# A change to a kernel

A Trainium2 kernel in Tile. Each change is traced through the code before it is run; then its result is given, and at the end why.

## The inputs

From the reference program:

~~~python
D_MODEL = 1024
BATCH = 1
SEQ = 256
DEPTH = 2
GRID_W = 64
CTX_LEN = 256
WIN_H = 8
WIN_W = 16
HD_A = 64
H_A = D_MODEL // 2 // HD_A
H_B = 4
DV_B = D_MODEL // 2 // H_B
DK_B = DV_B // 2
MLSTM_CHUNK = 64
HD_C = 128
H_C = D_MODEL // HD_C
KV_C = max(H_C // 4, 1)
Q_BLOCK = 128
ROPE_THETA = 10000.0
N_EXPERTS = 16
N_GROUPS = 4
EXP_PER_GROUP = N_EXPERTS // N_GROUPS
TOP_K = 2
D_FF_EXPERT = D_MODEL // 2
N_EVEN = (DEPTH + 1) // 2
N_ODD = DEPTH // 2
D_MIX = H_A * HD_A + H_B * DV_B
SIZES_EVEN = (H_A * HD_A, H_A * HD_A, H_A * HD_A,
              H_B * DK_B, H_B * DK_B, H_B * DV_B, H_B * DV_B, 4 * H_B)
D_IN_EVEN = sum(SIZES_EVEN)
SIZES_ODD = (H_C * HD_C, KV_C * HD_C, KV_C * HD_C)
D_IN_ODD = sum(SIZES_ODD)
EPS = 1e-6
NEG_BIG = -1e30
kernel_name = "hybrid_natten_mlstm_gqa_moe_prefix"
_drawn_inputs = setup_inputs
def setup_inputs(seed: int = 0) -> dict:
    key = jax.random.key(seed)
    ks = jax.random.split(key, 32)
    D = D_MODEL
    def nrm(k, shape, scale):
        return jax.random.normal(k, shape, jnp.float32) * scale
    i_b = nrm(ks[13], (N_EVEN, 2, H_B), 0.1)
    f_b = 3.0 + 3.0 * jax.random.uniform(ks[14], (N_EVEN, 2, H_B), jnp.float32)
    mlstm_gate_b = jnp.stack([i_b[:, 0], f_b[:, 0], i_b[:, 1], f_b[:, 1]], axis=1).reshape(N_EVEN, 4 * H_B)
    return {
        "x": nrm(ks[0], (BATCH, SEQ, D), 1.0),
        "c": nrm(ks[1], (BATCH, D), 1.0),
        "ctx": nrm(ks[2], (BATCH, CTX_LEN, D), 1.0),
        "c_ctx": nrm(ks[3], (D,), 1.0),
        "ada_w": nrm(ks[4], (DEPTH, D, 6 * D), 0.5 * D ** -0.5),
        "ada_b": nrm(ks[5], (DEPTH, 6 * D), 0.02),
        "norm_mix_g": 1.0 + nrm(ks[6], (DEPTH, D), 0.05),
        "norm_ffn_g": 1.0 + nrm(ks[7], (DEPTH, D), 0.05),
        "even_w_in": nrm(ks[8], (N_EVEN, D, D_IN_EVEN), D ** -0.5),
        "even_w_out": nrm(ks[9], (N_EVEN, D_MIX, D), D_MIX ** -0.5),
        "na_q_norm_g": 1.0 + nrm(ks[10], (N_EVEN, HD_A), 0.05),
        "na_k_norm_g": 1.0 + nrm(ks[11], (N_EVEN, HD_A), 0.05),
        "na_rpb": nrm(ks[12], (N_EVEN, H_A, 2 * WIN_H - 1, 2 * WIN_W - 1), 0.02),
        "mlstm_gate_b": mlstm_gate_b,
        "mlstm_norm_g": 1.0 + nrm(ks[15], (N_EVEN, H_B * DV_B), 0.05),
        "odd_w_in": nrm(ks[16], (N_ODD, D, D_IN_ODD), D ** -0.5),
        "odd_w_out": nrm(ks[17], (N_ODD, H_C * HD_C, D), (H_C * HD_C) ** -0.5),
        "gqa_q_norm_g": 1.0 + nrm(ks[18], (N_ODD, HD_C), 0.05),
        "gqa_k_norm_g": 1.0 + nrm(ks[19], (N_ODD, HD_C), 0.05),
        "router_w": nrm(ks[20], (D, N_EXPERTS), D ** -0.5),
        "router_b": nrm(ks[21], (N_EXPERTS,), 0.01),
        "exp_w1": nrm(ks[22], (DEPTH, N_EXPERTS, D, D_FF_EXPERT), D ** -0.5),
        "exp_w3": nrm(ks[23], (DEPTH, N_EXPERTS, D, D_FF_EXPERT), D ** -0.5),
        "exp_w2": nrm(ks[24], (DEPTH, N_EXPERTS, D_FF_EXPERT, D), D_FF_EXPERT ** -0.5),
    }
def setup_inputs(seed=0):
    import zlib
    import numpy as np
    out = dict(_drawn_inputs(seed))
    spreads = {}
    factors = {'na_q_norm_g': 8.0,
     'na_k_norm_g': 8.0,
     'na_rpb': 31.159,
     'mlstm_norm_g': 3.077,
     'gqa_q_norm_g': 8.0,
     'gqa_k_norm_g': 8.0}
    for name, (base, spread) in spreads.items():
        noise = np.random.default_rng([zlib.crc32(name.encode()), seed]).standard_normal(out[name].shape)
        drawn = base * np.exp(spread * noise) if base else spread * noise
        out[name] = __import__('jax').numpy.asarray(drawn.astype(out[name].dtype))
    for name, factor in factors.items():
        out[name] = (out[name] * factor).astype(out[name].dtype)
    return out
~~~

## The kernel

This version passes the check below. Parts that the changes do not touch are left out, as marked.

~~~python
import math
from contextlib import ExitStack
import concourse.bass as bass
import concourse.tile as tile
from concourse import mybir
F32 = mybir.dt.float32
F32R = mybir.dt.float32r
I32 = mybir.dt.int32
AF = mybir.ActivationFunctionType
OP = mybir.AluOpType
AX = mybir.AxisListType
PSUM = bass.MemoryType.PSUM
DRAM = bass.MemoryType.DRAM
P = 128
D = 1024
J = D // P
L = 256
S = 256
T = L + S
NB = T // P
# ... lines 21 to 23 left out
NE = 16
F = 512
EPS = 1e-6
NEG = -1e30
CAP, HALF = 128, 64
FAR = -3000.0
SMALL = (("c", (J, 2)), ("ada_b", (2, 6, J)), ("norm_mix", (2, J)), ("norm_ffn", (2, J)), ("na_q", (1,)), ("na_k", (1,)),
         ("mng", (H_B,)), ("gate_b", (1,)), ("rw", (J, 32)), ("rb", (NE,)), ("gqa", (2,)))
SMALLS = sum(math.prod(d) for _, d in SMALL)
CLR = 2
TA = 4
EARLY = [6,0,0,0,5,0,0,0]
BGA = [2]*4
BGM = [[0,1,0,1]]*4
RING3 = 4
# ... lines 39 to 45 stand in the diff
A1C=[2,1]*4
BGP=0
BGQ=0
PRE=2
YS=1
ADP=[0]*8
RINGX=1
PIN=1
# ... lines 54 to 76 left out
def _model(tc, nc, ctx, A, out, dbg):
    V, SC, PE, GP, SY = nc.vector, nc.scalar, nc.tensor, nc.gpsimd, nc.sync
    const = ctx.enter_context(tc.tile_pool(name="const", bufs=1, reuse_waits="tile"))
# ... lines 80 to 82 left out
    PB = {"a": 2, "t": 2, "o": 2, "pj": 1, "ad": 1}
    def pt_(shape, tag, dt=F32):
        return psum.tile(shape, dt, tag=tag, name=tag, bufs=PB[tag])
    def wt_(shape, tag, dt=F32):
        pool = cur["late"] if tag in cur.get("lt", ()) else cur["wk"]
        return pool.tile(shape, dt, tag=tag, name=tag, bufs=cur["wb"].get(tag, 1))
# ... lines 89 to 98 left out
    def slot_pool():
        rings.append(rings.pop(0))
# ... lines 101 to 104 left out
    def wtile(src, a, c, pool=None, t=None):
# ... lines 106 to 108 left out
        pin(SY.dma_start(t, src))
# ... lines 110 to 117 left out
    small, at_ = {}, 0
# ... lines 119 to 124 left out
        small[name] = t
# ... lines 126 to 128 left out
    slots = const.tile([P, P], F32, name="slots")
    GP.iota(slots, pattern=[[1, P]], base=0, channel_multiplier=0, allow_small_or_imprecise_dtypes=True)
    pidx = const.tile([P, 1], F32, name="pidx")
    GP.iota(pidx, pattern=[[0, 1]], base=0, channel_multiplier=1, allow_small_or_imprecise_dtypes=True)
    ident = const.tile([P, P], F32, name="ident")
    V.tensor_scalar(ident, jp, 0.0, None, op0=OP.is_equal)
    ones = const.tile([P, P], F32, name="ones")
# ... lines 136 to 140 left out
    V.tensor_scalar(home, pidx, float(T), None, op0=OP.add)
# ... lines 142 to 145 left out
    V.tensor_scalar(tri, jp, 0.0, None, op0=OP.is_gt)
    maskf = const.tile([P, P], F32, name="maskf")
    V.tensor_scalar(maskf, jp, 0.0, NEG, op0=OP.is_lt, op1=OP.mult)
    maskb = const.tile([P, P], F32, name="maskb")
    V.tensor_scalar(maskb, jp, 0.0, NEG, op0=OP.is_gt, op1=OP.mult)
# ... lines 151 to 156 left out
        x = const.tile(shape, F32, tag="nx%d" % math.prod(shape[1:]), name="nx", bufs=2)
        t = const.tile(shape, F32, tag="nt%d" % math.prod(shape[1:]), name="nt", bufs=2)
        V.tensor_scalar(x, src, mul, EPS, op0=OP.mult, op1=OP.add)
        V.tensor_scalar(dst.bitcast(I32), x.bitcast(I32), -0.5, float(0x5F3759DF), op0=OP.mult, op1=OP.add)
        for _ in range(3):
# ... lines 162 to 179 left out
    def square_sum(quads, j, tag, held=None):
        sq = wt_([P, T], tag)
        SC.activation(sq, XT[:, j, :], AF.Square)
        todo = {j: sq}
        if held is not None:
            held[j] = sq
            todo = dict(held) if len(held) == 4 else {}
# ... lines 187 to 189 left out
    def side_by_side(products):
        first = None
        for out, q, lhsT, rhs, start, stop in reversed(list(products)):
            with tc.issue_after(first.ins) if first else ExitStack():
                done = PE.matmul(out[32 * q:32 * q + 32, :], lhsT=lhsT, rhs=rhs, start=start, stop=stop)
            first = first or done
    def rstd_of(quads):
        n, nb = T, NB
# ... lines 198 to 206 left out
    def ada_tiles(l, g, pool=None):
        src = A["ada_w"][l].rearrange("(j p) c -> p j c", p=P)
        for k in range(J):
            yield wtile(src[:, k:k + 1, g * 2048:(g + 1) * 2048], 1, 2048, pool)
    def ada_group(l, g, tag="ad", tiles=None):
        ps = pt_([P, 512], tag)
# ... lines 213 to 217 left out
        pt = turned(ps, 512, "pj")
        for v in range(2):
            src = pt.rearrange("p jj (v h r) -> p v h jj r", v=2, h=2)[:, v, :, :, 0:2]
# ... lines 221 to 228 left out
    def splitw(w, eng=V):
        a, b = w.shape[1:] if len(w.shape) == 3 else (1, w.shape[1])
        both = []
# ... lines 232 to 260 left out
        PE.matmul(lp, lhsT=ones, rhs=prod, start=True, stop=True)
        V.tensor_reduce(lgb, lp.rearrange("p (m j e) -> p m e j", m=nm, j=J), axis=AX.X, op=OP.add)
        yield brow, lgb
    def moe_front(l, lat0, A2, pool):
        n0 = lat0 * L
        n, nm = T - n0, 2 - lat0
        nb = n // P
# ... lines 268 to 292 left out
        def finish(rt, put_row, brow, lgb):
# ... lines 294 to 307 left out
            R = lambda name, k=NE: rt.tile([P, nb, k], F32, name=name)
# ... lines 309 to 319 left out
            rank, gs, grank = R("rank"), R("gs", 4), R("grank", 4)
            msk, pos, wts = R("msk"), R("pos"), R("wts")
# ... lines 322 to 350 left out
    def extra_blocks(rt, msk, n, cap, tag, more=0):
        nb, nx = n // P, 2 * n // cap
        cn = pt_([P, NE], tag)
        for b in range(nb):
            PE.matmul(cn, lhsT=ones, rhs=msk[:, b, :], start=(b == 0), stop=(b == nb - 1))
        ext, inc, le = (rt.tile([P, NE], F32, name="ext"), rt.tile([P, NE], F32, name="inc"),
                        rt.tile([P, nx, NE], F32, name="le"))
        V.tensor_scalar(ext, cn, float(cap), None, op0=OP.is_gt)
        for k in range(2, n // cap):
            V.scalar_tensor_tensor(ext, cn, float(k * cap), ext, op0=OP.is_gt, op1=OP.add)
        V.tensor_tensor_scan(inc, ones[:, 0:NE], ext, 0.0, op0=OP.mult, op1=OP.add)
        V.tensor_tensor(le, inc[:, None, :].to_broadcast([P, nx, NE]), slots[:, 0:nx, None].to_broadcast([P, nx, NE]),
                        op=OP.is_le)
        lst = rt.tile([P, 3, nx], F32, name="lst")
        V.tensor_reduce(lst[:, 0, :], le, axis=AX.X, op=OP.add)
        V.tensor_tensor(le, le, ext[:, None, :].to_broadcast([P, nx, NE]), op=OP.mult)
        V.tensor_reduce(lst[:, 1, :], le, axis=AX.X, op=OP.add)
        V.tensor_tensor(lst[:, 2, :], slots[:, 0:nx], lst[:, 1, :], op=OP.subtract)
        V.tensor_scalar(lst[:, 2, :], lst[:, 2, :], 1.0, float(cap), op0=OP.add, op1=OP.mult)
        V.tensor_scalar(lst[:, 0, :], lst[:, 0, :], float(NE - 1), None, op0=OP.min)
        ctl = rt.tile([1, nx + 1 + more], I32, name="ctl")
        V.tensor_copy(ctl[:, 0:nx], lst[0:1, 0, :])
        V.tensor_copy(ctl[:, nx:nx + 1], inc[0:1, NE - 1:NE])
        return lst, ctl, nx
# ... lines 375 to 383 left out
        w1, w3, w2 = experts(l)
# ... lines 385 to 392 left out
    def moe_rows(finish, shift, rows, yacc, fst, st, rt, ahead1, tiles, pull):
        yr = None
        n, nb = T, NB
        w1, w3, w2 = experts(0)
        halves = {}
        def put_row(b, i, tp, r, shift):
            if i == 0:
                halves[b] = wt_([P, D], "xg")
            half = halves_of(halves[b], i)
# ... lines 402 to 407 left out
        pos, wts, msk = finish(rt, put_row, *shift)
# ... lines 409 to 442 left out
        def one_hot(pcol, gp=False):
            oh = wt_([P, P], "oh", F32R)
# ... lines 445 to 471 left out
        def x_turn(e):
            XH[e], XL[e] = wt_([P, J, P], "xh", F32R), wt_([P, J, P], "xl", F32R)
            for i in range(2):
                xt = pt_([P, 4, P], "a")
# ... lines 476 to 481 left out
                done = V.tensor_tensor(XL[e][:, s], xt, XH[e][:, s].bitcast(F32), op=OP.subtract)
            return done
        def up(e):
            H13[e] = []
            for _ in range(2):
                h_ = pt_([P, F], "o")
                H13[e].append(h_)
                for kk in range(4):
                    hi, lo = part()
                    for i in range(2):
                        k = 2 * kk + i
                        PE.matmul(h_, lhsT=XH[e][:, k, :], rhs=hi[:, i, :], start=(k == 0), stop=False)
                        PE.matmul(h_, lhsT=XH[e][:, k, :], rhs=lo[:, i, :], start=False, stop=False)
                        PE.matmul(h_, lhsT=XL[e][:, k, :], rhs=hi[:, i, :], start=False, stop=(k == J - 1))
# ... lines 496 to 499 left out
        def a_turn(e):
            at = pt_([P, 4, P], "pj")
            for k in range(4):
                PE.transpose(at[:, k, :], AC[e][:, k * P:(k + 1) * P], ident)
            AH[e], AL[e] = wt_([P, 4, P], "ah", F32R), wt_([P, 4, P], "al", F32R)
            SC.copy(AH[e], at)
            V.tensor_tensor(AL[e], at, AH[e].bitcast(F32), op=OP.subtract)
        def down_(e):
# ... lines 508 to 516 left out
            if e < NE - DIRECT:
                ys = wt_([P, D], "ys")
# ... lines 519 to 536 left out
        lst, ctl, nx = extra_blocks(rt, msk, n, CAP, "t")
        for _ in range(PRE):
            ahead.append(next(source))
        todo = nc.values_load(ctl[0:1, nx:nx + 1], min_val=0, max_val=nx)
        est = ExitStack()
        fb = est.enter_context(tc.tile_pool(name="fb0", bufs=1, reuse_waits="tile"))
        with tc.For_i(0, todo, 1) as it:
            e = nc.values_load(ctl[0:1, bass.ds(it, 1)], min_val=0, max_val=NE - 1)
            off = fb.tile([P, 1], F32, name="off")
            V.tensor_copy(off, lst[:, 2, bass.ds(it, 1)])
            px = fb.tile([P, nb], F32, name="px")
# ... lines 548 to 555 left out
            back = wt_([P, T], "y")
            way_back(ohs, back)
            xs = wt_([P, J, P], "xh")
            for i in range(2):
                xt = pt_([P, 4, P], "a")
# ... lines 561 to 564 left out
            for wsrc in (w1, w3):
                src = wsrc[bass.ds(e, 1)].rearrange("o p j f -> p (o j) f")
# ... lines 567 to 574 left out
            ac = wt_([P, F], "ac")
# ... lines 576 to 582 left out
            src = w2[bass.ds(e, 1)].rearrange("o p j d -> p (o j) d")
# ... lines 584 to 590 left out
            ys = wt_([P, D], "ys")
# ... lines 592 to 605 left out
        for e in range(NE + 1):
            if e < NE:
                up(e)
            if e + 1 < NE:
                x_turn(e + 1)
            if e == NE - 1:
                backs = wt_([P, 2, T], "xg", F32R)
                for d in range(NE - DIRECT, NE):
                    BACK[d] = wt_([P, T], "y", F32R) if d < NE - 2 else backs[:, NE - 1 - d, :]
                    way_back([one_hot(pos[:, b, d:d + 1]) for b in range(nb)], BACK[d])
            if e == NE:
                tiles = iter(list(tiles))
                ahead1(AH1)
                yr = [wslot().rearrange("p (a c) -> p a c", a=2) for _ in range(2)]
# ... lines 620 to 623 left out
            next(dn, None)
            if e < NE:
                gated(e)
            next(dn, None)
            next(dn, None)
            if e < NE:
                a_turn(e)
            next(dn, None)
            next(dn, None)
# ... lines 633 to 635 left out
        def put_back(j, es, first, last):
            for e in es:
                for y in Y[e]:
                    PE.matmul(acc[j], lhsT=y[:, j * P:(j + 1) * P], rhs=BACK[e], start=first, stop=last and y is Y[e][1],
                              skip_group_check=True)
                    first = False
        def sums(j):
            for b in range(nb):
                PE.matmul(acc[j][:, b * P:(b + 1) * P], lhsT=yr[b // 2][:, b % 2, j * P:(j + 1) * P], rhs=ident,
                          start=False, stop=b == nb - 1, skip_group_check=True)
        quads, held = pt_([P, T], "ad"), {}
        tags = ("a", "a", "o", "o", "pj", "t", "t", "a")
        for j0, j1 in ((0, 6), (6, 8)):
            for j in range(j0, j1):
                acc[j] = pt_([P, T], tags[j])
                put_back(j, range(NE - DIRECT, NE - 1), True, False)
            for j in range(j0, j1):
                put_back(j, (NE - 1,), False, False)
# ... lines 654 to 658 left out
    def moe_chip(finish, shift, fst, rt, rowp):
        n, nb = S, S // P
        w1, w3, w2 = experts(1)
        r_hi = rowp.tile([P, nb, D], F32R, name="r_hi")
        r_lo = rowp.tile([P, nb, D], F32R, name="r_lo")
        def put_row(b, i, tp, r, shift):
            t = wt_([P, F], "ac").rearrange("p (k q) -> p k q", k=J)
            hi, lo = halves_of(r_hi[:, b], i), halves_of(r_lo[:, b], i)
            V.scalar_tensor_tensor(t, tp, r, shift, op0=OP.mult, op1=OP.add)
            SC.copy(hi, t)
            GP.tensor_tensor(lo, t, hi.bitcast(F32), op=OP.subtract)
        pos, wts, msk = finish(rt, put_row, *shift)
        fst.close()
        fb = fst.enter_context(tc.tile_pool(name="fb1", bufs=1, reuse_waits="tile"))
        if RING4:
            ring4 = fst.enter_context(tc.tile_pool(name="ring4", bufs=RING4, reuse_waits="tile"))
            rings.extend([ring4] * RING4)
# ... lines 676 to 700 stand in the diff
                        for r in (r_hi, r_lo):
                            PE.matmul(xt[:, jj], lhsT=r[:, b, j * P:(j + 1) * P], rhs=oh[:, b],
                                      start=(b == 0 and r is r_hi), stop=(b == nb - 1 and r is r_lo))
                SC.copy(x[:, nj * q:nj * q + nj], xt)
                yield
        def up(hs, xs, load):
            for half in range(2):
                ws = [load(), load()]
                for h, x in zip(hs, xs):
                    for i in range(4):
                        k = 4 * half + i
# ... lines 712 to 717 stand in the diff
            a = ac[64:128].rearrange("p (k q) -> p k q", k=4)
            SC.activation(a, chunks(h[0:64]), AF.Silu)
            V.tensor_tensor(a, a, chunks(h[64:128]), op=OP.mult)
            return ac
        def a_turn(ac):
            at = pt_([P, 4, HALF], "ad")
            for k in range(4):
                PE.transpose(at[:, k, :], ac[64:128, k * P:(k + 1) * P], ident[64:128, 64:128])
            a = wt_([P, 4, HALF], "at")
            SC.copy(a, at)
            return a
        def row_of(w, i):
            return w[i][:, 0, :] if isinstance(w, list) else w[:, i, :]
        def down_pair(both, load, shared):
            y = [pt_([P, 512], "o") for _ in range(2)]
            ws = {(q, i): load() for q in range(2) for i in range(2 - shared)}
            for q, c in [(q, c) for c in range(2) for q in range(2)]:
                ws.setdefault((q, 1), ws[q, 0])
                for k in (2 * q, 2 * q + 1):
# ... lines 737 to 742 stand in the diff
            for q in range(2):
                w = load()
                for k in (2 * q, 2 * q + 1):
                    for c in range(2):
                        PE.matmul(y[64 * c:64 * c + 64, :], lhsT=a[:, k, :], rhs=w[:, k % 2, c * 512:(c + 1) * 512],
                                  start=(k == 0), stop=(k == 3))
            return y
        def weighted(ys, we):
            yh, yl = (wt_([P, D], t, F32R) for t in ("yh", "yl"))
            for c, y in enumerate(ys):
                s = slice(c * 512, (c + 1) * 512)
                SC.activation(yh[:, s], y, AF.Copy, scale=we)
                V.scalar_tensor_tensor(yl[:, s], y, we, yh[:, s].bitcast(F32), op0=OP.mult, op1=OP.subtract)
            return yh, yl
        def put_back(yh, yl, backs, last):
            for j in range(J):
                for y in (yh, yl):
                    if len(backs) == 1:
                        l, back = y[:, j * P:(j + 1) * P], backs[0]
                    else:
                        l, back = y[:, j % 4 * P:(j % 4 + 1) * P], backs[j // 4]
                    PE.matmul(acc[j // 2][:, j % 2, :], lhsT=l, rhs=back, start=False, stop=last and y is yl,
                              skip_group_check=True)
# ... lines 766 to 786 stand in the diff
        early.extend(wtile(*src) if i not in (XS, YT) else None for i, src in enumerate(srcs))
        if XS < 12:
# ... lines 789 to 862 stand in the diff
                px = fb.tile([P, nb, 1], F32, name="px")
                V.tensor_copy(px, pos[:, :, bass.ds(e, 1)])
# ... lines 865 to 880 stand in the diff
                V.tensor_copy(we, wp[:, S:S + 1])
                back = wt_([P, 2, S], "back")
                for c in range(2):
                    V.tensor_scalar(back[:, c, :], wp[:, 0:S], pslot[:, 1 + c:2 + c], None, op0=OP.is_equal)
                s1, s3, s2 = (w[bass.ds(e, 1)].rearrange("o p j f -> p (o j) f") for w in (w1, w3, w2))
                ex = [w[bass.ds(e, 1)].rearrange("o p j f -> p (o j) f") for w in (w1, w3, w2)]
                srcs = [(w[:, 4 * q:4 * q + 4, :], 4, F) for q in range(2) for w in ex[0:2]]
# ... lines 888 to 894 stand in the diff
                for j in range(J):
                    o = pt_([P, S], "a")
# ... lines 897 to 926 stand in the diff
            w, y = load(), pt_([P, 256], "o")
            for k in range(4):
                for i in range(2):
                    PE.matmul(y[64 * i:64 * i + 64, :], lhsT=ats[0][:, k, :], rhs=w[:, k, 256 * i:256 * i + 256],
                              start=(k == 0), stop=(k == 3))
            s = slice(256 * c, 256 * c + 256)
            SC.activation(yh[:, s], y, AF.Copy, scale=we)
            V.scalar_tensor_tensor(yl[:, s], y, we, yh[:, s].bitcast(F32), op0=OP.mult, op1=OP.subtract)
# ... lines 935 to 945 left out
    zp = m0.enter_context(tc.tile_pool(name="zp", bufs=1, reuse_waits="tile"))
    qz = [zp.tile([P, 2, T], F32, tag="qz", name="qz", bufs=5) for _ in range(4)]
    oa_hi, oa_lo = {}, {}
    mqz = [zp.tile([P, T], F32, tag="mqz", name="mqz", bufs=H_B) for _ in range(H_B)]
    mo = [zp.tile([P, T], F32, tag="mo", name="mo", bufs=H_B) for _ in range(H_B)]
    wk = m0.enter_context(tc.tile_pool(name="wk", bufs=2, reuse_waits="tile"))
    cur.update(wk=wk, wb={"hi": 2, "lo": 2, "y": 3, "p": 3, "mx": 4, "sm": 4, "rd": 4, "rn": 2})
    rstd = token_rstd()
    for _ in ada_group(0, 0):
        pass
    qsel = const.tile([P, 2], F32, name="qsel")
    V.tensor_scalar(qsel, hsel[:, 0:2], small["na_q"], HD_A ** -0.5, op0=OP.mult, op1=OP.mult)
    msel = const.tile([P, 2], F32, name="msel")
    V.tensor_scalar(msel, hsel[:, 0:2], DK_B ** -0.5, None, op0=OP.mult)
    mng, gbias = small["mng"], small["gate_b"]
    A1, B1 = affine(0, 0, "mix")
    mst = ExitStack()
    mp = mst.enter_context(tc.tile_pool(name="mp", bufs=1, reuse_waits="tile"))
    mk = mp.tile([P, 2, T], F32, name="mk")
    mv = mp.tile([P, NB, H_B, DV_B + 1], F32, name="mv")
    cols = mp.tile([P, 3, NB, 64], F32, name="cols")
# ... lines 967 to 975 left out
    for j in range(J):
        if j == 1:
            parts.append(splitw(w[:, :, P:256]))
        y = wt_([P, T], "y")
        for m, eng in enumerate((V, GP)):
# ... lines 981 to 984 left out
        V.tensor_tensor(h_lo[j], y, h_hi[j].bitcast(F32), op=OP.subtract)
# ... lines 986 to 992 left out
    def mm3(ps, hi, lo, xhi, xlo, first, last, flip=False):
        f = (lambda a, b, **k: PE.matmul(ps, lhsT=b, rhs=a, **k)) if flip else (lambda a, b, **k: PE.matmul(ps, lhsT=a, rhs=b, **k))
        f(hi, xhi, start=first, stop=False)
        f(lo, xhi, start=False, stop=False)
        f(hi, xlo, start=False, stop=last)
    first = [pt_([P, T], t) for t in ("pj", "o")]
    for k in range(J):
        for ps, (hi, lo) in zip(first, parts):
# ... lines 1001 to 1003 left out
        ps = pt_([P, T], tag)
# ... lines 1005 to 1008 left out
        ps = [pt_([P, 512], t) for t in ("pj", "o", "a", "o")]
# ... lines 1010 to 1027 left out
        for _ in range(n):
# ... lines 1029 to 1049 left out
        side_by_side((quads, m, hsel, sq, True, True) for m, sq in enumerate(sqs))
# ... lines 1051 to 1063 left out
    def attention(pr):
        nb_ = ap.tile([P, 2, 6, 64], F32, tag="nab", name="nab", bufs=2)
        SY.dma_start(nb_, A["nabias"][:, 2 * pr:2 * pr + 2])
        for lat in range(2):
# ... lines 1068 to 1097 left out
            if not lat:
                both = zp.tile([P, 2, T], F32R, tag="qz", name="oa", bufs=5)
# ... lines 1100 to 1109 left out
    def gates():
# ... lines 1111 to 1115 left out
        for r in range(2):
            src = wg.rearrange("p j (r fi x) -> p j r fi x", r=2, fi=2)[:, :, r]
# ... lines 1118 to 1120 left out
        ps = pt_([P, T], "pj")
        for k in range(J):
            mm3(ps, ghi[:, k, :], glo[:, k, :], h_hi[k], h_lo[k], k == 0, k == J - 1)
        V.tensor_scalar(gz, ps, gbias, None, op0=OP.add)
# ... lines 1125 to 1129 left out
        V.tensor_scalar(b_, a_, 1.0, None, op0=OP.add)
        V.tensor_scalar(c_, b_, -1.0, None, op0=OP.add)
        V.tensor_tensor(c_, a_, c_, op=OP.subtract)
        SC.activation(a_, b_, AF.Ln)
        V.reciprocal(b_, b_)
        V.tensor_tensor(c_, c_, b_, op=OP.mult)
        V.tensor_tensor(a_, a_, c_, op=OP.add)
# ... lines 1137 to 1146 left out
        V.tensor_tensor_scan(fc, one, lf, 0.0, op0=OP.mult, op1=OP.add)
# ... lines 1148 to 1181 left out
        V.tensor_scalar(jp, ones, dep, 0.0, op0=OP.mult, op1=OP.mult)
# ... lines 1183 to 1188 left out
    for pr in range(4):
# ... lines 1190 to 1193 left out
        for _ in range(2):
            next(filler, None)
            bg(BGA[pr])
    for _ in filler:
# ... lines 1198 to 1216 left out
        pr = h // 2
# ... lines 1218 to 1274 left out
        V.tensor_tensor(t, tp, mo[h], op=OP.mult)
# ... lines 1276 to 1278 left out
        V.tensor_tensor(om_lo[h], t, om_hi[h].bitcast(F32), op=OP.subtract)
# ... lines 1280 to 1326 left out
    for j, _ in enumerate(parts_[6]):
# ... lines 1328 to 1331 left out
        for _ in range(EARLY[j]):
# ... lines 1333 to 1335 left out
    rt = st.enter_context(tc.tile_pool(name="rt0", bufs=1, reuse_waits="tile"))
    wk = st.enter_context(tc.tile_pool(name="ew0", bufs=2, reuse_waits="tile"))
    cur.update(wk=wk, wb={"y": 1, "xg": 4, "xh": XHB, "xl": XHB, "ys": YSB, "hi": HLB, "lo": HLB, "oh": 4, "ah": 2, "al": 2, "ac": ACB, "idx": 6, "we": 6},
               lt=("ys", "ah", "al", "ac", "oh", "idx", "we"))
# ... lines 1340 to 1352 left out
    wk = m1.enter_context(tc.tile_pool(name="wk1", bufs=2, reuse_waits="tile"))
    cur.update(wk=wk, lt=(), wb={"hi": 2, "lo": 2, "x": XB, "y": 2, "sq": SQB, "p": PBUF, "mx": 4, "sm": 4, "pT": 2})
# ... lines 1355 to 1386 left out
        ps = pt_([P, n], tag)
# ... lines 1388 to 1391 left out
        V.tensor_scalar(dst, ps, g, None, op0=OP.mult)
# ... lines 1393 to 1398 left out
        PE.matmul(rp, lhsT=rot, rhs=d, start=True, stop=True)
# ... lines 1400 to 1402 left out
        V.tensor_tensor(d, d, t, op=OP.add)
    def heads(todo, tags, other=iter(())):
# ... lines 1405 to 1413 left out
        back = None
        for i, h in enumerate(todo):
# ... lines 1416 to 1422 left out
            back = sq, dst, t0, at_[h]
# ... lines 1424 to 1435 left out
        ps = [pt_([P, 256], t) for t in ("pj", "o", "ad", "o")]
        for half in range(2):
# ... lines 1438 to 1445 left out
    def attend(h):
        kv = h // (H_C // KV_C)
        pT = wt_([P, NB, S], "pT")
        for b in range(2):
# ... lines 1450 to 1460 left out
            for c in range(NB):
                PE.transpose(tp[:, c, :], p[:, c * P:(c + 1) * P], ident)
            (SC.copy if b else V.tensor_copy)(pT[:, :, b * P:(b + 1) * P], tp)
        o = pt_([P, S], "o")
        for c in range(NB):
            PE.matmul(o, lhsT=v1[:, c, kv * P:(kv + 1) * P], rhs=pT[:, c, :], start=(c == 0), stop=(c == NB - 1))
        o_hi[h] = c1.tile([P, S], F32R, tag="q1", name="o_hi", bufs=H_C)
        SC.copy(o_hi[h], o)
        V.tensor_tensor(o_lo[:, h, :], o, o_hi[h].bitcast(F32), op=OP.subtract)
    w_out1 = A["odd_w_out"][0].rearrange("(j p) c -> p j c", p=P)
    def out_half1(k0):
        for c in range(2):
            w = wtile(w_out1[:, k0:k0 + 4, c * 512:(c + 1) * 512], 4, 512)
            for m in range(4):
                hi, lo = splitw(w[:, :, m * P:(m + 1) * P])
                ps = pt_([P, S], ("pj", "o")[m % 2] if k0 else "pj")
# ... lines 1477 to 1479 left out
                yield
    ada = ada_group(1, 1, A1T, ada_tiles(1, 1, ring2))
    other = normed(0)
    front = heads((0, 1, 2, 3, 8, 9), ("t", "pj"), other)
    next(front)
    rstd = rstd_of(quads)
    for _ in normed(1):
        pass
    for i, _ in enumerate(front):
        bg(A1A[i])
    for m in range(KV_C):
        bc = pt_([P, T], "t")
        spread(bc, lambda b: rk1[:, m, b:b + 1].to_broadcast([P, P]), NB)
        V.tensor_tensor(k1[:, m, :], k1[:, m, :], bc, op=OP.mult)
    values()
    qs = heads((4, 5, 6, 7), ("pj",))
    next(qs)
    for h in range(4):
        attend(h)
        next(qs)
        bg(A1B[h])
    for _ in qs:
# ... lines 1502 to 1507 left out
    for h in range(4, H_C):
        attend(h)
        for i in range(2):
            next(filler)
# ... lines 1512 to 1515 left out
    A2, B2 = affine(1, 3, "ffn")
    *_, shift = moe_shift(1, 1, frp, "pj", B2)
    step, finish = moe_front(1, 1, A2, frp)
    with tc.issue_after(last_exp["q"].ins):
        SC.activation(nothing, ones[:, 0:1], AF.Sigmoid)
    for j, _ in enumerate(out_half1(4)):
        step(j)
    m1.close()
# ... lines 1524 to 1534 stand in the diff
    zero = wt_([P, P], "row")
    GP.memset(zero, 0.0)
    moe_chip(finish, shift, fst, rt, wk)
    fst.close()
    st.close()
def layout(inputs):
    import numpy as np
    a = {k: np.asarray(v) for k, v in inputs.items()}
# ... lines 1543 to 1545 left out
    r["xT"] = np.ascontiguousarray(np.concatenate([a["ctx"][0], a["x"][0]], axis=0).T)
# ... lines 1547 to 1551 left out
    r["smalls"] = np.ascontiguousarray(np.concatenate([
        np.stack([rows(a["c_ctx"]), rows(a["c"][0])], axis=2).reshape(P, -1),
# ... lines 1554 to 1556 left out
        np.broadcast_to(a["router_b"], (P, NE)), a["gqa_q_norm_g"][0][:, None], a["gqa_k_norm_g"][0][:, None]], axis=1))
# ... lines 1558 to 1561 left out
    rpb = np.concatenate([a["na_rpb"][0], np.full((H_A, 15, 1), NEG, np.float32)], axis=2)
# ... lines 1563 to 1569 left out
    t = np.arange(S)
    ang = np.concatenate([(t // 64).astype(f32)[:, None] * inv, (t % 64).astype(f32)[:, None] * inv], axis=1)
    r["rope"] = np.ascontiguousarray(np.stack([np.repeat(np.cos(ang).T, 2, axis=0), np.repeat(np.sin(ang).T, 2, axis=0)], axis=1))
# ... lines 1573 to 1577 left out
def kernel(**inputs):
# ... lines 1579 to 1581 left out
    from concourse import mybir as _mybir
    from concourse.bass_utils import run_bass_kernel_spmd as _run
# ... lines 1584 to 1588 left out
    out = nc.dram_tensor("out_0_dram", (D, S), F32, kind="ExternalOutput").ap()
# ... lines 1590 to 1593 left out
~~~

## The check

Each version is built for the chip and then run in the instruction-level simulator with its race detector on. The run must end, and the outputs must be finite and agree with the reference within bounds. A version can fail by a data race, a semaphore race, a deadlock, NaN or inf, wrong values, a read of memory that it has not written, or a refusal by the build. The simulator fills memory that was never written with NaN and refuses most reads of bytes that still belong to an earlier tile. Tile gives a tile its slot at its first write; tiles of one tag take their slots in the order in which the code first writes them, while other ready work may be reordered; a deadlock over slots is found when the kernel is built.

## Change 1, to the kernel above

~~~diff
--- before.py
+++ after.py
@@ -39,7 +39,6 @@
 DIRECT = 2
 LOOPAT=1
 LOOK1=4
-SHP=12
 A1T='a'
 A1A=[2,2,2,2,1,0]
 A1B=[0]*4
@@ -676,25 +675,27 @@
         acc = [pt_([P, 2, S], t) for t in ("a", "a", "t", "t")]
         for t in acc:
             PE.matmul(t, lhsT=zero, rhs=zero[:, None, :].to_broadcast([P, 4, P]), start=True, stop=False, skip_group_check=True)
-        LAST = NE - 1
-        SHARED = SHP
-        XTRA = SHARED + 1
-        PAIRS = [(2 * i, 2 * i + 1) for i in range(8)] + [(NE,)]
+        QUART = HALF // 2
+        FIX, MED = 2, 5
+        DYN = NE - FIX
+        SMALL0 = FIX + 2 + MED - 1
+        LANES = SMALL0 + DYN - 1 - MED + 1
+        LAST = LANES - 1
+        GROUPS = [(2 * i, 2 * i + 1) for i in range(LAST // 2)] + [(LAST,)]
         OH, X = {}, {}
-        def expert_of(p):
-            return 0 if p in (SHARED, XTRA) else LAST - p if p < SHARED else NE + 1 - p
-        def pick(ps, cols):
-            oh = wt_([P, nb, 4, HALF], "oh", F32R)[:, :, 0:len(ps)]
-            V.tensor_tensor(oh, slots[:, None, None, 0:HALF].to_broadcast([P, nb, len(ps), HALF]),
-                            cols.to_broadcast([P, nb, len(ps), HALF]), op=OP.is_equal)
-            x = wt_([P, J, 4, HALF], "x")[:, :, 0:len(ps)]
+        def pick(ps, cols, width=HALF):
+            m = len(ps)
+            oh = wt_([P, nb, 4 * HALF], "oh", F32R)[:, :, 0:m * width].rearrange("p b (l r) -> p b l r", r=width)
+            V.tensor_tensor(oh, slots[:, None, None, 0:width].to_broadcast([P, nb, m, width]),
+                            cols.to_broadcast([P, nb, m, width]), op=OP.is_equal)
+            x = wt_([P, J, 4 * HALF], "x")[:, :, 0:m * width]
             for i, p in enumerate(ps):
-                OH[p], X[p] = (oh, i), x[:, :, i, :]
-            yield from picked(oh, x, len(ps))
-        def picked(oh, x, ne):
-            nj = 8 // ne
+                OH[p], X[p] = (oh, i), x[:, :, i * width:(i + 1) * width]
+            yield from picked(oh.rearrange("p b l r -> p b (l r)"), x, m * width)
+        def picked(oh, x, cols):
+            nj = 1 << (512 // cols).bit_length() - 1
             for q in range(J // nj):
-                xt = pt_([P, nj, ne, HALF], "pj")
+                xt = pt_([P, nj, cols], "pj")
                 for jj in range(nj):
                     j = nj * q + jj
                     for b in range(nb):
@@ -712,6 +713,13 @@
                         for c in range(2):
                             PE.matmul(h[64 * c:64 * c + 64, :], lhsT=x[:, k, :], rhs=ws[c][:, i, :],
                                       start=(k == 0), stop=(k == J - 1))
+        def up_small(h, xs, load):
+            for half in range(2):
+                ws = [[load(), load()] for _ in xs]
+                for i in range(4):
+                    k = 4 * half + i
+                    side_by_side((h, 2 * c + e, xs[e][:, k, :], ws[e][c][:, i, :], k == 0, k == J - 1)
+                                 for e in range(2) for c in range(2))
         def gated(h):
             ac = wt_([P, F], "ac")
             chunks = lambda t: t.rearrange("p (q k) -> p k q", k=4)
@@ -737,6 +745,14 @@
                     for i, a in enumerate(both):
                         PE.matmul(y[c][64 * i:64 * i + 64, :], lhsT=a[:, k, :], rhs=row_of(ws[q, i], k % 2)[:, c * 512:(c + 1) * 512],
                                   start=(k == 0), stop=(k == 3))
+            return y
+        def down_small(a, load):
+            y = pt_([P, 512], "o")
+            for q in range(2):
+                ws = [load() for _ in range(2)]
+                for k in (2 * q, 2 * q + 1):
+                    side_by_side((y, 2 * c + e, a[:, k, QUART * e:QUART * (e + 1)], ws[e][:, k % 2, c * 512:(c + 1) * 512],
+                                  k == 0, k == 3) for e in range(2) for c in range(2))
             return y
         def down_one(a, load):
             y = pt_([P, 512], "o")
@@ -766,21 +782,20 @@
         def pass_tiles():
             ex = {}
             def of(w, p):
-                if p < 4:
-                    return w[expert_of(p)]
-                return w[bass.ds(ex[p], 1)].rearrange("o p j f -> p (o j) f")
-            for es in PAIRS:
-                es = [e for e in es if e != XTRA]
+                return w[p] if p < FIX else w[bass.ds(ex[p], 1)].rearrange("o p j f -> p (o j) f")
+            for es in GROUPS:
+                es = [e for e in es if e != FIX + 1]
                 for e in es:
-                    if e > 3:
-                        c = nx + 1 + expert_of(e)
-                        ex[e] = nc.values_load(ctl[0:1, c:c + 1], engines=[mybir.EngineType.SP], min_val=0, max_val=LAST)
-                    for q in range(2):
-                        for w in (w1, w3):
-                            yield of(w, e)[:, 4 * q:4 * q + 4, :], 4, F
+                    if e >= FIX:
+                        c = nx + 1 + e
+                        ex[e] = nc.values_load(ctl[0:1, c:c + 1], engines=[mybir.EngineType.SP], min_val=0, max_val=NE - 1)
+                small = SMALL0 <= es[0] < LAST
+                for e, q in [(e, q) for q in range(2) for e in es] if small else [(e, q) for e in es for q in range(2)]:
+                    for w in (w1, w3):
+                        yield of(w, e)[:, 4 * q:4 * q + 4, :], 4, F
                 for q in range(2):
                     for e in es:
-                        yield (of(w2, e)[:, 2 * q:2 * q + 2, :], 2, D) if e < NE else (of(w2, e)[:, :, q * 512:(q + 1) * 512], 4, 512)
+                        yield (of(w2, e)[:, 2 * q:2 * q + 2, :], 2, D) if e < LAST else (of(w2, e)[:, :, q * 512:(q + 1) * 512], 4, 512)
         tiles, early = pass_tiles(), []
         load = lambda: early.pop(0) if early else wtile(*next(tiles))
         srcs = [next(tiles) for _ in range(12)]
@@ -789,74 +804,112 @@
             early[XS] = wtile(*srcs[XS], t=wt_([P, 2048], "x"))
         if YT < 12:
             early[YT] = [wtile(srcs[YT][0][:, i:i + 1], 1, D, t=wt_([P, D], t)) for i, t in enumerate(("yh", "yl"))]
-        first = pick(range(4), pos[:, :, 12:16][:, :, ::-1, None])
+        first = pick(range(FIX), pos[:, :, 0:FIX, None])
         for _ in first:
             pass
-        lst, ctl, nx = extra_blocks(rt, msk, n, HALF, "ad", NE + 1)
         R = lambda name, *k: rt.tile([P, *k], F32, name=name)
-        taken, xe, fl = R("taken", 1), R("xe", 1), R("fl", NE + 1)
-        own, other = R("own", NE), R("other", NE)
-        V.tensor_scalar(taken, lst[:, 0, 0:1], LAST - 3.5, None, op0=OP.is_lt)
-        V.tensor_tensor(xe, lst[:, 0, 0:1], taken, op=OP.mult)
-        V.tensor_scalar(own, slots[:, 0:NE], xe, None, op0=OP.is_equal)
-        V.tensor_scalar(other, slots[:, 0:NE], xe, None, op0=OP.not_equal)
-        V.tensor_tensor(fl[:, 0:NE], slots[:, 0:NE], other, op=OP.mult)
-        V.tensor_copy(fl[:, 0:1], xe)
-        V.tensor_copy(fl[:, NE:], taken)
-        V.tensor_copy(ctl[:, nx + 1:], fl[0:1, :])
-        off, pw, pt = R("offx", 1), R("pw", 2, nb, 32), R("pwt", 2, nb, NE)
-        V.scalar_tensor_tensor(off, taken, 1e6, lst[:, 2, 0:1], op0=OP.mult, op1=OP.add)
+        cn = pt_([P, NE], "ad")
+        for b in range(nb):
+            PE.matmul(cn, lhsT=ones, rhs=msk[:, b, :], start=(b == 0), stop=(b == nb - 1))
+        key, rank = R("key", DYN), R("rankx", DYN)
+        sq_ = [P, DYN, DYN]
+        both = wt_([P, F], "ac")[:, 0:2 * DYN * DYN].rearrange("p (t r e) -> p t r e", t=2, r=DYN)
+        ahead_, perm = both[:, 0], both[:, 1]
+        V.scalar_tensor_tensor(key, cn[:, FIX:], float(NE), slots[:, 0:DYN], op0=OP.mult, op1=OP.subtract)
+        V.tensor_tensor(ahead_, key[:, None, :].to_broadcast(sq_), key[:, :, None].to_broadcast(sq_), op=OP.is_gt)
+        V.tensor_reduce(rank, ahead_, axis=AX.X, op=OP.add)
+        V.tensor_tensor(perm, rank[:, None, :].to_broadcast(sq_), slots[:, 0:DYN, None].to_broadcast(sq_), op=OP.is_equal)
+        nx = 16
+        ctl = rt.tile([1, nx + 1 + LANES], I32, name="ctl")
+        who, byrank = ahead_, R("byrank", DYN)
+        V.tensor_tensor(who, perm, slots[:, None, FIX:NE].to_broadcast(sq_), op=OP.mult)
+        V.tensor_reduce(byrank, who, axis=AX.X, op=OP.add)
+        def lanes_of(put):
+            put(FIX, 0, 1)
+            put(FIX + 2, 1, MED - 1)
+            put(SMALL0, MED + 1, DYN - 1 - MED)
+            put(LAST, MED, 1)
+        lanes_of(lambda l, r, m: V.tensor_copy(ctl[:, nx + 1 + l:][:, 0:m], byrank[0:1, r:r + m]))
+        pw, pr = R("pw", 2, nb, 32), R("pwr", 2, nb, DYN)
+        y = wt_([P, T], "y")
+        pt = y[:, 0:nb * DYN * DYN].rearrange("p (b r e) -> p b r e", b=nb, r=DYN)
         V.memset(pw, FAR)
         for t, src in enumerate((pos, wts)):
-            V.tensor_tensor(pt[:, t], src, own[:, None, :].to_broadcast([P, nb, NE]), op=OP.mult)
-        V.tensor_reduce(pw[:, :, :, SHARED], pt, axis=AX.X, op=OP.add)
-        V.tensor_copy(pw[:, 1, :, XTRA], pw[:, 1, :, SHARED])
-        V.tensor_scalar(pw[:, 0, :, XTRA], pw[:, 0, :, SHARED], off, 1e6, op0=OP.subtract, op1=OP.add)
-        for t, src in enumerate((pos, wts)):
-            V.tensor_tensor(pt[:, t], src, other[:, None, :].to_broadcast([P, nb, NE]), op=OP.mult)
-            for p0, p1 in ((0, SHARED), (XTRA + 1, NE + 1)):
-                e0, e1 = expert_of(p1 - 1), expert_of(p0) + 1
-                swap = pw[:, t, :, p0:p1]
-                V.tensor_tensor(swap, src[:, :, 0:1].to_broadcast([P, nb, p1 - p0]),
-                                own[:, None, e0:e1][:, :, ::-1].to_broadcast([P, nb, p1 - p0]), op=OP.mult)
-                V.tensor_tensor(swap, swap, pt[:, t, :, e0:e1][:, :, ::-1], op=OP.add)
+            for b in range(nb):
+                V.tensor_tensor(pt[:, b], perm, src[:, b, None, FIX:].to_broadcast(sq_), op=OP.mult)
+            V.tensor_reduce(pr[:, t], pt, axis=AX.X, op=OP.add)
+            V.tensor_copy(pw[:, t, :, 0:FIX], src[:, :, 0:FIX])
+        lanes_of(lambda l, r, m: V.tensor_copy(pw[:, :, :, l:l + m].rearrange("p t b l -> p (t b) l"),
+                                               pr[:, :, :, r:r + m].rearrange("p t b l -> p (t b) l")))
+        V.tensor_copy(pw[:, 1, :, FIX + 1], pw[:, 1, :, FIX])
+        V.tensor_scalar(pw[:, 0, :, FIX + 1], pw[:, 0, :, FIX], float(HALF), None, op0=OP.subtract)
         V.tensor_scalar(pw[:, 0], pw[:, 0], 1e3, None, op0=OP.min)
         pp = pt_([32, S], "ad")
         for b in range(nb):
             PE.transpose(pp[:, b * P:(b + 1) * P], pw[:, 0, b, :], ident)
         SC.copy(posT[0:32], pp)
+        cap, over, ext, inc = R("cap", NE), R("over", NE), R("ext", NE), R("inc", NE)
+        V.memset(cap, float(HALF))
+        V.tensor_scalar(over[:, FIX:], rank, float(MED), float(QUART), op0=OP.is_le, op1=OP.mult)
+        V.tensor_scalar(cap[:, FIX:], rank, 0.0, float(HALF), op0=OP.is_equal, op1=OP.mult)
+        V.scalar_tensor_tensor(cap[:, FIX:], over[:, FIX:], float(QUART), cap[:, FIX:], op0=OP.add, op1=OP.add)
+        V.tensor_tensor(over, cn, cap, op=OP.subtract)
+        V.tensor_scalar(ext, over, 0.0, None, op0=OP.is_gt)
+        for k in range(1, n // HALF):
+            V.scalar_tensor_tensor(ext, over, float(k * HALF), ext, op0=OP.is_gt, op1=OP.add)
+        V.tensor_tensor_scan(inc, ones[:, 0:NE], ext, 0.0, op0=OP.mult, op1=OP.add)
+        le, lst = y[:, 0:nx * NE].rearrange("p (x e) -> p x e", e=NE), R("lst", 3, nx)
+        sq_ = [P, nx, NE]
+        V.tensor_tensor(le, inc[:, None, :].to_broadcast(sq_), slots[:, 0:nx, None].to_broadcast(sq_), op=OP.is_le)
+        V.tensor_reduce(lst[:, 0, :], le, axis=AX.X, op=OP.add)
+        V.tensor_tensor(le, le, ext[:, None, :].to_broadcast(sq_), op=OP.mult)
+        V.tensor_reduce(lst[:, 1, :], le, axis=AX.X, op=OP.add)
+        V.tensor_tensor(lst[:, 2, :], slots[:, 0:nx], lst[:, 1, :], op=OP.subtract)
+        V.tensor_tensor(le, slots[:, None, 0:NE].to_broadcast(sq_), lst[:, 0, :, None].to_broadcast(sq_), op=OP.is_equal)
+        V.tensor_tensor(le, le, cap[:, None, :].to_broadcast(sq_), op=OP.mult)
+        V.tensor_reduce(lst[:, 1, :], le, axis=AX.X, op=OP.add)
+        V.scalar_tensor_tensor(lst[:, 2, :], lst[:, 2, :], float(HALF), lst[:, 1, :], op0=OP.mult, op1=OP.add)
+        V.tensor_scalar(lst[:, 0, :], lst[:, 0, :], float(NE - 1), None, op0=OP.min)
+        V.tensor_copy(ctl[:, 0:nx], lst[0:1, 0, :])
+        V.tensor_copy(ctl[:, nx:nx + 1], inc[0:1, NE - 1:NE])
         def way(es):
             m = len(es)
+            small = SMALL0 <= es[0] < LAST
             wp = pt_([P, S + 1], "ad")
-            for c in range(2):
+            w = QUART if small else HALF
+            for c in range(P // w):
                 e = es[c % m]
                 oh, i = OH[e]
                 for b in range(nb):
-                    PE.matmul(wp[64 * c:64 * c + 64, S:], lhsT=oh[:, b, i].bitcast(F32), rhs=pw[:, 1, b, e:e + 1],
+                    PE.matmul(wp[w * c:w * c + w, S:], lhsT=oh[:, b, i].bitcast(F32), rhs=pw[:, 1, b, e:e + 1],
                               start=(b == 0), stop=(b == nb - 1))
             row = wt_([P, P], "row", F32R)
-            V.tensor_copy(row.rearrange("p (m r) -> p m r", m=m), ident[:, es[0]:es[0] + m, None].to_broadcast([P, m, P // m]))
+            r = P // w // m
+            V.tensor_copy(row.rearrange("p (r m w) -> p r m w", r=r, m=m),
+                          ident[:, None, es[0]:es[0] + m, None].to_broadcast([P, r, m, w]))
             PE.matmul(wp[:, 0:S], lhsT=row, rhs=posT, start=True, stop=True)
             we = wt_([P, 1], "we")
             V.tensor_copy(we, wp[:, S:])
             back = wt_([P, 2, S], "back", F32R)
             backs = []
-            for c in range(2 // m):
-                V.tensor_scalar(back[:, c, :], wp[:, 0:S], pslot[:, (0 if m == 2 else 1 + c):][:, 0:1], None, op0=OP.is_equal)
+            for c in range(r):
+                V.tensor_scalar(back[:, c, :], wp[:, 0:S], pslot[:, (3 if small else 1 if m == 1 else 0) + c:][:, 0:1], None, op0=OP.is_equal)
                 backs.append(back[:, c, :])
             return we, backs
         def columns(ps):
             return pw[:, 0, :, ps[0]:ps[-1] + 1][:, :, :, None]
         def later():
-            for ps in (range(4, 8), range(8, 12), range(12, 16), range(16, 17)):
+            for ps in (range(2, 6), range(6, SMALL0)):
                 yield from pick(ps, columns(ps))
+            small = range(SMALL0, LAST)
+            yield from pick(small, columns(small), QUART)
+            yield from pick((LAST,), columns((LAST,)))
         dst = out.rearrange("(j p) t -> p j t", p=P)
         def residual1(j, ps):
             V.scalar_tensor_tensor(XT[:, j, L:], ps, mod[1][:, 5, j, 1:2], XT[:, j, L:], op0=OP.mult, op1=OP.add)
         def further():
             todo = nc.values_load(ctl[0:1, nx:nx + 1], min_val=0, max_val=nx)
-            start = nc.values_load(ctl[0:1, nx + 1 + NE:], min_val=0, max_val=1)
-            with tc.For_i(start, todo, 1) as it:
+            with tc.For_i(0, todo, 1) as it:
                 e = nc.values_load(ctl[0:1, bass.ds(it, 1)], min_val=0, max_val=NE - 1)
                 off = fb.tile([P, 1], F32, name="off")
                 V.tensor_copy(off, lst[:, 2, bass.ds(it, 1)])
@@ -865,16 +918,15 @@
                 V.tensor_scalar(px, px, off, None, op0=OP.subtract)
                 wx = fb.tile([P, nb, 1], F32, name="wx")
                 V.tensor_copy(wx, wts[:, :, bass.ds(e, 1)])
-                oh = fb.tile([P, nb, 1, HALF], F32R, name="ohf")
-                x = wt_([P, J, 1, HALF], "y")
-                V.tensor_tensor(oh, slots[:, None, None, 0:HALF].to_broadcast([P, nb, 1, HALF]),
-                                px[:, :, :, None].to_broadcast([P, nb, 1, HALF]), op=OP.is_equal)
-                for _ in picked(oh, x, 1):
+                oh = fb.tile([P, nb, HALF], F32R, name="ohf")
+                x = wt_([P, J, HALF], "y")
+                V.tensor_tensor(oh, slots[:, None, 0:HALF].to_broadcast([P, nb, HALF]), px.to_broadcast([P, nb, HALF]), op=OP.is_equal)
+                for _ in picked(oh, x, HALF):
                     pass
                 wp = pt_([P, S + 2], "ad")
                 for b in range(nb):
                     for c in range(2):
-                        PE.matmul(wp[64 * c:64 * c + 64, S:S + 1], lhsT=oh[:, b, 0].bitcast(F32), rhs=wx[:, b, :],
+                        PE.matmul(wp[64 * c:64 * c + 64, S:S + 1], lhsT=oh[:, b].bitcast(F32), rhs=wx[:, b, :],
                                   start=(b == 0), stop=(b == nb - 1))
                 spread(wp, lambda b: px[:, b, :].to_broadcast([P, P]), nb)
                 we = fb.tile([P, 1], F32, name="wef")
@@ -888,7 +940,7 @@
                 srcs += [(ex[2][:, 2 * q:2 * q + 2, :], 2, D) for q in range(2)]
                 load = lambda: wtile(*srcs.pop(0))
                 h = pt_([P, F], "o")
-                up([h], [x[:, :, 0, :]], load)
+                up([h], [x], load)
                 y = down_one(a_turn(gated(h)), load)
                 ys = wt_([P, F], "ac")
                 SC.activation(ys, y, AF.Copy, scale=we)
@@ -897,30 +949,37 @@
                     PE.matmul(o, lhsT=ys[:, j % 4 * P:(j % 4 + 1) * P], rhs=back[:, j // 4, :], start=True, stop=True)
                     residual1(j, o)
                 SY.dma_start(dst, XT[:, :, L:])
+        AHEAD = [(2, 2), (1, 1), (1, 1), (1, 1), (1, 0), (0, 0), (0, 0), (0, 0), (0, 0)]
         picks, prev = later(), None
-        for n_, es in enumerate(PAIRS):
-            shared = XTRA in es
+        for es in GROUPS:
+            shared, small = FIX in es, SMALL0 <= es[0] < LAST
             acs = []
             if shared:
                 hs = [pt_([P, F], "o") for _ in es]
                 up(hs, [X[e] for e in es], load)
                 acs = [gated(h) for h in hs]
+                put_back(*prev, False)
             else:
-                for e in es:
+                for e in es[0:1] if small else es:
                     h = pt_([P, F], "o")
-                    up([h], [X[e]], load)
+                    if small:
+                        up_small(h, [X[e] for e in es], load)
+                    else:
+                        up([h], [X[e]], load)
                     acs.append(gated(h))
                     if prev and e == es[0]:
                         put_back(*prev, False)
-            if shared:
-                put_back(*prev, False)
             we, backs = way(es)
             ats = [a_turn(acs[0])]
-            next(picks, None)
+            before, after = AHEAD.pop(0)
+            for _ in range(before):
+                next(picks)
             if len(es) == 2:
-                ats.append(a_turn(acs[1]))
-                ys = down_pair(ats, load, shared)
-                next(picks, None)
+                if not small:
+                    ats.append(a_turn(acs[1]))
+                ys = [down_small(ats[0], load)] if small else down_pair(ats, load, shared)
+                for _ in range(after):
+                    next(picks)
                 prev = (*weighted(ys, we), backs)
         yh, yl = (wt_([P, F], t, F32R) for t in ("yh", "yl"))
         for c in range(2):
@@ -1524,11 +1583,13 @@
     st = ExitStack()
     rt = st.enter_context(tc.tile_pool(name="rt1", bufs=1, reuse_waits="tile"))
     wk = st.enter_context(tc.tile_pool(name="ew1", bufs=1, reuse_waits="tile"))
-    pslot = wk.tile([P, 3], F32, name="pslot")
+    pslot = wk.tile([P, 5], F32, name="pslot")
     V.memset(pslot, FAR)
     for q in range(2):
         for c in (0, 1 + q):
             V.tensor_scalar(pslot[64 * q:64 * q + 64, c:c + 1], pidx[64 * q:64 * q + 64], -64.0 * q, None, op0=OP.add)
+    for q in range(4):
+        V.tensor_scalar(pslot[32 * q:32 * q + 32, 3 + q // 2:4 + q // 2], pidx[32 * q:32 * q + 32], -32.0 * q, None, op0=OP.add)
     posT = wk.tile([P, S], F32R, name="posT")
     GP.memset(posT.bitcast(F32), 0.0)
     cur.update(wk=wk, wb={"y": 1, "oh": 2, "x": 2, "ac": 2, "at": 3, "back": 2, "we": 2})
~~~

### Trace

1. The diff, hunk by hunk.
 - Constants: `SHP` goes.
 - Lanes: `QUART`, `FIX`, `MED`, `LANES`, `GROUPS` replace `PAIRS`. `pick`/`picked` get a width (tags "oh", "x", "pj").
 - `up_small`, `down_small`: 32-row quadrants of an "o" bank.
 - `pass_tiles`: new tile order and new `ctl` indices.
 - Routing: `extra_blocks` is inlined. `cn` and `pp` use "ad"; `both` uses "ac"; `y` uses "y"; the rt tiles are `key`, `rankx`, `byrank`, `pw`, `pwr`, `cap`, `over`, `ext`, `inc`, `lst`, `ctl`.
 - `way`, `later`, `further`: width and lane changes.
 - Main loop: `AHEAD` schedules the picks.
 - `pslot` grows to 5 columns.

2. Lane arithmetic. DYN=14, SMALL0=2+2+5-1=8, LANES=8+14-1-5+1=17, LAST=16. `GROUPS` is (0,1)…(14,15),(16,), nine groups. `lanes_of` puts rank 0 in lane 2, ranks 1–4 in lanes 4–7, ranks 6–13 in lanes 8–15 and rank 5 in lane 16. Lane 3 is the second half of rank 0. All 14 ranks are placed once.

3. Rank permutation. `key = cn*16 - slot` has distinct values, since slot<16, so ties cannot repeat a rank. `ahead_[r,e] = key[e] > key[r]`, and its sum over e is rank[r]. `perm[r,e] = rank[e]==r`, and `who` sums to expert number e+2 because `slots[:, None, FIX:NE]` starts at 2. `who` overwrites `ahead_` only after the reduce has read it, an overlap Tile tracks. `both` needs 2*196=392 of 512 columns; `pt` needs 2*196=392 of 512.

4. Is any unwritten `ctl` word read? `ctl` has 34 words. Words 17+l are written for l=2, 4..7, 8..15, 16. `pass_tiles` loads `c = nx + 1 + e` for e>=2 without e==3, the same set; lanes 0 and 1 use `w[p]`. Words 0..16 are written before `further` loads them. The first 12 `next(tiles)` cover group (0,1): 8 up tiles plus 4 `w2` tiles, so the generator stops before it touches `ctl` or `nx`. Nothing unwritten is read.

5. Is other new memory written before use? `over[:, FIX:]` is a partial scratch, and `V.tensor_tensor(over, cn, cap, op=OP.subtract)` fills the whole of it before the full read. `cap` is memset to 64 and then set in columns 2..15: rank 0 gives 32+32+64=128, ranks 1–5 give 64, ranks 6+ give 32. `pw` is memset, so lanes 17..31 hold FAR. `pslot` is memset too. In small groups `weighted` fills only columns 0:512 of `yh`/`yl`; `put_back` with two backs reads `j % 4 * P`, again within 0:512.

6. Does "ad" with one buffer deadlock? `cn` is read last by the `over` subtraction, which follows the transposes into `pp` in the code. `pp` must therefore wait for that vector instruction. It needs `cap` and `rank`, produced by vector work independent of `pp`; only `SC.copy(posT[0:32], pp)` reads `pp`. The edge runs from vector to tensor with no return, so the transposes are merely late. Each `way` and `a_turn` takes "ad" afterwards in order.

7. Pick schedule. For cols=256 `nj` is 1<<(2-1)=2, four yields; for 128 it is 4, two yields; for 64 it is 8, one yield. Every `xt` is 512 fp32, exactly one bank. `later()` yields 4+2+4+1=11. `AHEAD` asks for 4+2+2+2+1=11, so a bare `next` never runs out. Lanes 2–5 finish in group 0, lanes 6,7 in group 1, lanes 8–15 over groups 2 and 3, lane 16 in group 4. Each `X` and `OH` exists before its group.

8. Slots of "x" and "oh" at two buffers. The pick of 8–15 begins in group (4,5) after that group's `up` and `way`, the last readers of lanes 2–5. Lane 16 begins in (8,9), after lanes 6,7 were last read in (6,7). Lanes 6,7 begin in (2,3), after lanes 0,1 ended. If `XS` put a weight tile in "x", lanes 2–5 take that slot. The value of `XS` is not printed; the tile's readers are group 0's own matmuls, which need no output of that pick.

9. `up_small`. Weights are yielded as q, then e, then (w1,w3); the code loads per half, per x, two tiles, which matches. Output quadrant 2c+e puts w1 in partitions 0–63 and w3 in 64–127, which `gated` combines into `ac[64:128]`. `a_turn` gives columns 32e+r. `start` is k==0 in each quadrant. The Trainium skill's PSUM page says a first matmul clears bits over the bank times only the quadrants written, so four interleaved groups in different quadrants stay independent. All have K=128, hence different column tiles rather than different row tiles.

10. `down_small`. Tiles come per q, e0 then e1, as yielded. y partitions are 64c+32e+r. `way` with w=32 writes `we` at 32c' for lane `es[c' % 2]`, the same order. `row` unpacks (r m w) as 64r+32m+w, also the same. `pslot` column 3 covers rows 0–63 and column 4 rows 64–127, each with value p mod 32. So `backs[0]` goes to model chunks 0–3 and `backs[1]` to 4–7, agreeing with y's halves.

11. The other `way` cases. Pairs: w=64, r=1, column 0. Lane 16: r=2, columns 1 and 2. Shared pair (2,3): position minus 64 in lane 3 and equal weights, with two `x` slices against one loaded weight set. Loads for the shared group are one expert's four up and two down tiles, as `down_pair` with `range(2 - shared)` expects. The tail still takes `(4, 512)` tiles because `e < LAST` fails for 16.

12. Overflow. Over the cap, blocks of 64 start at `lst[:,2] = 64*k + cap`. Counts up to 256 over cap 32 give at most 224, and thresholds 0, 64, 128, 192 cover that. Could the total exceed 16 blocks? Eight small lanes just over 32 already force about 462 of 512 assignments, leaving few for others; 16 is ample. `le` is 256 columns of `y`, written after `pt`'s last read. In `further`, `x` of [P,8,64] takes "y" after that.

13. Operand legality. `key` and `over` read one PSUM input. Starts at partitions 32, 64, 96 span 32. Access patterns keep at most four dimensions. `(t b)` merges because strides are uniform. Space growth in rt is a few hundred bytes per partition; "x", "oh", "ac" keep their shapes. `small` becomes local to `moe_chip`, and no printed line there reads the outer dictionary; lines 935–945 are not printed.

14. Weighing. The riskiest new access is `cn` held across `pp` in a one-buffer PSUM tag; it closes because the `over` subtraction depends only on vector work. Lane, weight and partition orders agree throughout. The forecast is a pass, with residual doubt over unprinted tail lines and slot scheduling around `XS`.

Verdict before the run: it passes the check (chance of passing: 84 in 100).

### Result

The version passed the check. It also gave the right result on a Trainium2 chip.

## Why change 1 passed

A near version read memory that it had not written, or went out of bounds:

~~~text
RuntimeError: Attempt to read data for sbuf tensor x_8586 (id: 1571) accessed memory that's potentially conflicting with
  - x_8412 (line 87, 
~~~

From that version to this one:

~~~diff
--- before.py
+++ after.py
@@ -950,4 +950,5 @@
                     residual1(j, o)
                 SY.dma_start(dst, XT[:, :, L:])
+        AHEAD = [(2, 2), (1, 1), (1, 1), (1, 1), (1, 0), (0, 0), (0, 0), (0, 0), (0, 0)]
         picks, prev = later(), None
         for es in GROUPS:
@@ -971,10 +972,13 @@
             we, backs = way(es)
             ats = [a_turn(acs[0])]
-            next(picks, None)
+            before, after = AHEAD.pop(0)
+            for _ in range(before):
+                next(picks)
             if len(es) == 2:
                 if not small:
                     ats.append(a_turn(acs[1]))
                 ys = [down_small(ats[0], load)] if small else down_pair(ats, load, shared)
-                next(picks, None)
+                for _ in range(after):
+                    next(picks)
                 prev = (*weighted(ys, we), backs)
         yh, yl = (wt_([P, F], t, F32R) for t in ("yh", "yl"))
~~~

`pick` publishes `X[p]` before the tile is filled: `picked` writes `x[:, nj * q:nj * q + nj]` one block per `yield`, so lanes 2–5 (256 columns, `nj`=2) need four steps before `up` reads all eight `k` blocks. `first` now fills lanes 0 and 1 only, so all four steps must fall in group (0,1). `AHEAD`'s `(2, 2)` supplies them. Then 1+1 fills lanes 6 and 7, the 1+1 of groups (4,5) and (6,7) fills lanes 8–15, and one step in (8,9) fills lane 16: 4+2+2+2+1=11, exactly what `later()` yields.

The near version made two `next(picks, None)` calls per pair. After group (0,1), blocks 0–3 of lanes 2–5 were written and 4–7 were not, yet group (2,3)'s `up` reads `k` up to 7. Those bytes still belonged to the slot's earlier tile, which fits the refused read of `x_8586` against `x_8412`. The message is cut short, so that these are the lanes 2–5 tile and its predecessor is likely, not shown. It would also have been late for lanes 8–15: two of their four steps fell after group (8,9)'s `up_small`.

The deciding rule comes from the code (fill per `yield`) and from the check's stated refusal of reads of an earlier tile's bytes.

The trace in hindsight. The forecast was right. Step 7 decided it: it counted the yields per pick, matched them to `AHEAD` and found each `X` complete before its group. Step 14 nevertheless ranked `cn` across `pp` as riskiest, where the near run broke in the pick schedule.

Step 13 is false: "Space growth in rt is a few hundred bytes". Unpadded, the replaced rt tiles sum to 1816 bytes per partition and the new ones to 1488, a drop of 328.

Step 8 rested on the unprinted `XS`, and step 13 on unprinted lines 935–945. The simulator pass settles both doubts for the build and check; the right result on the chip is a separate run.

To carry over. When a change regroups work fed by a generator that fills a tile in parts, count the parts finished before the first read of the whole tile, group by group, as well as the total number of steps.
